# A change to a kernel

A Trainium2 kernel in Tile. Each change is traced through the code before it is run; then its result is given, and at the end why.

## The inputs

From the reference program:

~~~python
D_MODEL = 1024
BATCH = 1
SEQ = 256
DEPTH = 2
ATT_HEADS = 8
ATT_HEAD_DIM = 64
ATT_WIDTH = ATT_HEADS * ATT_HEAD_DIM
MOBA_BLOCK = 256
MOBA_TOPK = 3
MOBA_Q_CHUNK = 32
RET_HEADS = 4
RET_HEAD_DIM = 128
RET_WIDTH = RET_HEADS * RET_HEAD_DIM
RET_CHUNK = 128
ROPE_BASE = 10000.0
IN_PROJ_WIDTH = 3 * ATT_WIDTH + 4 * RET_WIDTH
D_FF = 2816
N_EXPERTS = 8
TOP_K = 2
EXPERT_D_FF = 2816
MOE_GROUP = 128
EPS = 1e-6
HEAD_DIM = 64
BLOCK_Q = 128
ROPE_THETA = 10000.0
GRID_W = 64
N_EVEN = (DEPTH + 1) // 2
N_ODD = DEPTH // 2
GMLP_GROUPS = 8
GMLP_GROUP_DIM = 64
GMLP_CHUNK = 128
GMLP_WIDTH = GMLP_GROUPS * GMLP_GROUP_DIM
DIFF_HEADS = 4
DIFF_D = 64
DIFF_V = 2 * DIFF_D
MLA_HEADS = 8
MLA_Q_RANK = 256
MLA_KV_RANK = 128
MLA_NOPE = 64
MLA_ROPE = 32
MLA_V = 64
GQA_Q_HEADS = 8
GQA_KV_HEADS = 2
GQA_GROUP = GQA_Q_HEADS // GQA_KV_HEADS
GQA_DIM = 64
EVEN_IN = 2 * GMLP_WIDTH + 2 * DIFF_HEADS * 2 * DIFF_D + DIFF_HEADS * DIFF_V
EVEN_OUT = GMLP_WIDTH + DIFF_HEADS * DIFF_V
def setup_inputs(seed=0):
    out = dict(first_inputs(seed))
    for name, value in second_inputs(seed + 1).items():
        if name != "x":
            out[name + "_2"] = value
    return out
def setup_inputs(seed=0):
    import zlib
    import numpy as np
    out = dict(_drawn_inputs(seed))
    spreads = {}
    factors = {'ret_out_g': 3.069,
     'ffn1_norm_2': 5.212,
     'ffn2_norm_2': 6.627,
     'ev_norm_2': 3.275,
     'ev_sgu_norm_2': 8.0,
     'ev_b_s_2': 7.55,
     'ev_q_norm_2': 8.0,
     'ev_k_norm_2': 8.0,
     'ev_lam_q1_2': 57.346,
     'ev_lam_k1_2': 56.753,
     'ev_lam_q2_2': 8.0,
     'ev_lam_k2_2': 5.119,
     'ev_sub_norm_2': 23.388,
     'od_norm_2': 8.0,
     'od_cq_norm_2': 8.0,
     'od_ckv_norm_2': 8.0,
     'od_mla_q_norm_2': 8.0,
     'od_mla_k_norm_2': 8.0,
     'od_gqa_q_norm_2': 8.0,
     'od_gqa_k_norm_2': 8.0}
    for name, (base, spread) in spreads.items():
        noise = np.random.default_rng([zlib.crc32(name.encode()), seed]).standard_normal(out[name].shape)
        drawn = base * np.exp(spread * noise) if base else spread * noise
        out[name] = __import__('jax').numpy.asarray(drawn.astype(out[name].dtype))
    for name, factor in factors.items():
        out[name] = (out[name] * factor).astype(out[name].dtype)
    return out
~~~

## The kernel

This version passes the check below. Parts that the changes do not touch are left out, as marked.

~~~python
import math
from contextlib import ExitStack
import numpy as np
import concourse.bass as bass
import concourse.tile as tile
from concourse import mybir
F32 = mybir.dt.float32
F32R = mybir.dt.float32r
I32 = mybir.dt.int32
U32 = mybir.dt.uint32
AF = mybir.ActivationFunctionType
ALU = mybir.AluOpType
AX = mybir.AxisListType
PSUM = bass.MemoryType.PSUM
P = 128
D = 1024
NKT = 8
DFF = 2816
NCH = DFF // 256
NFT = DFF // P
NE = 8
EPS = 1e-6
MAGIC = float(0x5F3759DF)
LAM_INIT = 0.8 - 0.6 * float(np.exp(-0.3 * 0))
class Block:
    def __init__(self, tc, a, es):
        self.tc, self.nc, self.a = tc, tc.nc, a
        nc = self.nc
        pool = lambda n, b, **k: es.enter_context(tc.tile_pool(name=n, bufs=b, **k))
        self.cp = pool("const", 1)
        self.rawp = pool("raw", 3)
        self.hip = pool("hi", 3)
        self.lop = pool("lo", 3)
        self.hp = pool("ht", 1)
        self.wk = pool("wk", 2)
        self.st = pool("st", 4)
# ... lines 37 to 42 stand in the diff
        nc.scalar.activation(self.cs, craw, AF.Silu)
        self.ones = self.const("ones", [P, P])
        self.ident = self.const("ident", [P, P])
        self.x = [self.cp.tile([P, D], F32, name=f"x{t}") for t in range(2)]
    def const(self, name, shape, src=None, pool=None):
        t = (pool or self.cp).tile(shape, F32, name=f"c_{name}")
        self.nc.scalar.dma_start(t, self.a[name] if src is None else src)
        return t
    def bcast(self, name, src, n, pool):
# ... lines 52 to 61 stand in the diff
        l = self.lop.tile([P, 2048], F32R, name="wlo", tag="wlo")[:, :n]
        nc.vector.tensor_sub(l, r, h.bitcast(F32))
        return h, l
    def split(self, h, l, src):
        self.nc.scalar.copy(h, src)
        self.nc.vector.tensor_sub(l, src, h.bitcast(F32))
    def mm3(self, out, lh, ll, rh, rl, start, stop):
        mm = self.nc.tensor.matmul
        mm(out, lh, rh, start=start, stop=False)
        mm(out, lh, rl, start=False, stop=False)
        mm(out, ll, rh, start=False, stop=stop)
    def rsqrt(self, ss, n, mean):
        nc = self.nc
        v, xh, y, d = (self.st.tile([P, n], F32, name=f"rs_{k}{n}", tag=f"rs_{k}{n}") for k in "vxyd")
        yi = self.st.tile([P, n], I32, name=f"rs_i{n}", tag=f"rs_i{n}")
        nc.vector.tensor_scalar(v, ss, 1.0 / mean, EPS, op0=ALU.mult, op1=ALU.add)
        nc.vector.tensor_scalar(yi, v.bitcast(I32), 1, None, op0=ALU.logical_shift_right)
        nc.vector.tensor_scalar(y.bitcast(I32), yi, -1.0, MAGIC, op0=ALU.mult, op1=ALU.add)
        nc.vector.tensor_scalar(xh, v, -0.5, None, op0=ALU.mult)
        for _ in range(3):
            if n == 1:
                nc.vector.scalar_tensor_tensor(d, y, xh, y, op0=ALU.mult, op1=ALU.mult)
            else:
                nc.vector.tensor_mul(d, y, y)
                nc.vector.tensor_mul(d, d, xh)
            nc.vector.scalar_tensor_tensor(y, d, 1.5, y, op0=ALU.add, op1=ALU.mult)
        return y
    def sumsq(self, src, n):
        s = self.st.tile([P, 1], F32, name="ss", tag="ss")
        junk = self.wk.tile([P, D], F32, name="junk", tag="junk", bufs=1)[:, :n]
        self.nc.scalar.activation(junk, src, AF.Square, accum_out=s)
        return s
    def group_rsqrt(self, src, groups, n):
        nc = self.nc
        sq = self.wk.tile([P, D], F32, name="junk", tag="junk", bufs=1)[:, :groups * n]
        nc.scalar.activation(sq.rearrange("p (g n) -> p g n", n=n), src, AF.Square)
        s = self.st.tile([P, groups], F32, name=f"gs{groups}", tag=f"gs{groups}")
        nc.vector.tensor_reduce(s, sq.rearrange("p (g n) -> p g n", n=n), AX.X, ALU.add)
        return self.rsqrt(s, groups, n)
    def transposed(self, src, n, out=None):
        p = self.pt.tile([P, 512], F32, name="pt", tag="pt")
        for j in range(n):
            self.nc.tensor.transpose(p[:, j * P:(j + 1) * P], src[:, j * P:(j + 1) * P], self.ident)
        return p[:, :n * P].rearrange("p (j n) -> p j n", n=P)
    def to_features(self, src, h, l, n, gain=None):
        nc = self.nc
        for g in range(0, n, 4):
            k = min(4, n - g)
            p = self.transposed(src[:, g * P:(g + k) * P], k)
            if gain is not None:
                t = self.wk.tile([P, 512], F32, name="tf", tag="tf")[:, :k * P].rearrange("p (j n) -> p j n", n=P)
                nc.vector.tensor_mul(t, p, gain[:, g:g + k].unsqueeze(2).to_broadcast([P, k, P]))
                p = t
            self.split(h[:, g:g + k], l[:, g:g + k], p)
    def features(self, t):
        return (self.hp.tile([P, NKT, P], F32R, name=f"hT{t}", tag=f"hT{t}"),
                self.hp.tile([P, NKT, P], F32R, name=f"lT{t}", tag=f"lT{t}"))
    def project(self, f, tiles, width=512, evac=None):
        for t in range(2):
            q = self.pa.tile([P, 512], F32, name="pa", tag="pa")[:, :width]
            per = NKT // len(tiles)
            for k in range(NKT):
                h, l = tiles[k // per]
                s = slice((k % per) * width, (k % per + 1) * width)
                self.mm3(q, f[t][0][:, k], f[t][1][:, k], h[:, s], l[:, s], k == 0, k == NKT - 1)
            evac(t, q)
    def out_product(self, f, src, nkt, evac, ts=(0, 1), hold=2):
        acc = {(t, c): self.pc.tile([P, 512], F32, name="acc", tag="pc") for t in ts for c in range(2)}
        n = nkt // 2
        held = []
        def part(i, t, w):
            for k in range(2):
                for c in range(2):
                    s = slice(k * D + c * 512, k * D + c * 512 + 512)
                    kt = 2 * i + k
                    self.mm3(acc[t, c], f[t][0][:, kt], f[t][1][:, kt], w[0][:, s], w[1][:, s], kt == 0, kt == nkt - 1)
        for i in range(n):
            w = self.weights(src[i])
            if i < n - hold:
                for t in ts:
                    part(i, t, w)
            else:
                held.append((i, w))
        for t in ts:
            for i, w in held:
# ... lines 147 to 159 stand in the diff
                g = self.wk.tile([P, 256], F32, name="g", tag="g")
                u = self.wk.tile([P, 256], F32, name="u", tag="u")
                if rstd is None:
                    nc.scalar.activation(g, q[:, :256], AF.Silu)
                    nc.vector.tensor_mul(u, g, q[:, 256:])
# ... lines 165 to 174 stand in the diff
    def softmax(self, s, n, kn, scale, pool, sums, mask=None):
        nc = self.nc
        e = pool.tile([P, 2, 256], F32, name="e", tag="e")[:, :n, :kn]
        m = self.st.tile([P, n], F32, name="mx", tag="mx")
        if mask is not None:
            nc.vector.scalar_tensor_tensor(e, s, scale, mask.unsqueeze(1).to_broadcast([P, n, kn]), op0=ALU.mult, op1=ALU.add)
            nc.vector.tensor_reduce(m, e, AX.X, ALU.max, negate=True)
            for j in range(n):
                nc.scalar.activation(e[:, j], e[:, j], AF.Exp, bias=m[:, j:j + 1], accum_out=sums[:, j:j + 1])
        else:
            nc.vector.tensor_reduce(m, s, AX.X, ALU.max, negate=True)
            nm = self.st.tile([P, n], F32, name="nm", tag="nm")
            nc.vector.tensor_scalar(nm, m, scale, None, op0=ALU.mult)
            for j in range(n):
                nc.scalar.activation(e[:, j], s[:, j], AF.Exp, bias=nm[:, j:j + 1], scale=scale, accum_out=sums[:, j:j + 1])
        return e
    def keys_first(self, e, n, kn, pool):
        nk = kn // P
        p = self.pt.tile([P, 512], F32, name="pt", tag="pt")
# ... lines 194 to 200 left out
    def rope(self, dst, src, tc_, ts_, heads, off, blocks, half, pool):
        nc = self.nc
        hd = off + blocks * 2 * half
        d3 = dst.rearrange("p (h d) -> p h d", h=heads)
        s3 = src.rearrange("p (h d) -> p h d", h=heads)
# ... lines 206 to 217 left out
    def gained_tables(self, cc, ss, gain, blocks, half, pool, name):
# ... lines 219 to 221 left out
        ts_ = pool.tile([P, 2, n], F32, name=f"ts_{name}")
        nc.vector.tensor_mul(tc_, cc, gain.unsqueeze(1).to_broadcast([P, 2, n]))
        for b in range(blocks):
            for i in range(2):
                a0, a1 = b * 2 * half + i * half, b * 2 * half + (1 - i) * half
# ... lines 227 to 260 stand in the diff
            self.credit -= 1
# ... lines 262 to 276 stand in the diff
            gm = gate()
            s = slice(c * 512, c * 512 + 512)
            m = self.wk.tile([P, 512], F32, name="tf", tag="tf")
            nc.vector.tensor_mul(m, p, gm[:, s])
            nc.vector.tensor_add(self.x[t][:, s], self.x[t][:, s], m)
        return evac
    def hybrid_mixer(self, l, f, gm, es):
        nc, tc, a = self.nc, self.tc, self.a
        mp = es.enter_context(tc.tile_pool(name=f"mix{l}", bufs=1))
        m2 = es.enter_context(tc.tile_pool(name=f"mixb{l}", bufs=2))
        rcc = self.const("ret_cc", [P, 2, P], pool=mp)
        rss = self.const("ret_ss", [P, 2, P], pool=mp)
        decay = self.const("decay", [P, 4, 384], pool=mp)
        mask = self.const("mask", [P, 256], pool=mp)
        gain = self.const("mix_g", [P, NKT], src=a["mix_g"][l], pool=mp)
        qT, kT, qrT, krT = (mp.tile([P, 4, 256], F32, name=f"{n}{l}") for n in ("qT", "kT", "qrT", "krT"))
        va, vr, gr = ([mp.tile([P, 512], F32, name=f"{n}{t}_{l}") for t in range(2)] for n in ("va", "vr", "gr"))
        om = [mp.tile([P, D], F32, name=f"om{t}_{l}") for t in range(2)]
        def to_T(dst):
            def evac(t, q):
                e = m2.tile([P, 512], F32, name="ev", tag="ev")
                nc.scalar.copy(e, q)
                nc.any.tensor_copy(dst[:, :, t * P:(t + 1) * P], self.transposed(e, 4))
            return evac
        def rotated(dst):
            def evac(t, q):
                e = m2.tile([P, 512], F32, name="ev", tag="ev")
                nc.scalar.copy(e, q)
                o = m2.tile([P, 512], F32, name="ro", tag="ro")
                self.rope(o, e, rcc[:, t], rss[:, t], 4, 0, 1, 64, m2)
                nc.any.tensor_copy(dst[:, :, t * P:(t + 1) * P], self.transposed(o, 4))
            return evac
        def keep(dst):
# ... lines 310 to 317 left out
        for t in range(2):
            kn = (t + 1) * P
            sums = self.st.tile([P, 8], F32, name="sums", tag="sums")
            o = self.pc.tile([P, 512], F32, name="acc", tag="pc")
            for g in range(2):
                s = [self.pc.tile([P, 512], F32, name="acc", tag="pc")[:, :2 * kn].rearrange("p (i k) -> p i k", i=2) for _ in range(2)]
# ... lines 324 to 340 left out
            nc.vector.tensor_scalar(oa, oa, r, None, op0=ALU.mult)
# ... lines 342 to 345 left out
        for h in range(4):
            p = self.pc.tile([P, 512], F32, name="acc", tag="pc")
            nc.tensor.matmul(p[:, :256], krT[:, h, :P], qrT[:, h, :], start=True, stop=True)
            nc.tensor.matmul(p[:, 256:384], krT[:, h, P:], qrT[:, h, P:], start=True, stop=True)
            s = m2.tile([P, 384], F32, name="sT", tag="sT", bufs=4)
            nc.vector.tensor_mul(s, p[:, :384], decay[:, h])
            sT.append(s)
        orr = []
        for t in range(2):
            o = self.pc.tile([P, 512], F32, name="acc", tag="pc")
            for h in range(4):
                c = slice(h * P, (h + 1) * P)
# ... lines 358 to 363 left out
            nc.scalar.copy(e, o)
# ... lines 365 to 367 left out
            orr.append(e)
        chunk(6, gate)
        mf = []
        for t in range(2):
            nc.vector.tensor_mul(om[t][:, 512:], orr[t], gr[t])
            mf.append(self.features(t))
# ... lines 374 to 415 stand in the diff
            iota = self.const("iota", [P, P], pool=mp)
            rw = self.const("router", [P, NKT, NE], pool=mp)
            hh = [mp.tile([P, D], F32R, name=f"hh{t}") for t in range(2)]
            hl = [mp.tile([P, D], F32R, name=f"hl{t}") for t in range(2)]
# ... lines 420 to 438 stand in the diff
                tile_ = lambda n, w, d=F32: mp.tile([P, w], d, name=f"{n}{t}")
                m8, i8, ix = tile_("m8", 8), tile_("i8", 8, U32), tile_("ix", 2)
                nc.vector.max(m8, lg[t])
                nc.vector.max_index(i8, m8, lg[t])
                nc.vector.tensor_copy(ix, i8[:, :2])
# ... lines 444 to 446 left out
                nc.vector.tensor_scalar(den, e2, 1.0, None, op0=ALU.add)
                nc.vector.reciprocal(den, den)
                nc.vector.tensor_mul(e2, e2, den)
                m1, m2, w = tile_("m1", 8), tile_("m2", 8), tile_("wt", 8)
                nc.vector.tensor_scalar(m1, iota[:, :NE], ix[:, 0:1], None, op0=ALU.is_equal)
                nc.vector.tensor_scalar(m2, iota[:, :NE], ix[:, 1:2], None, op0=ALU.is_equal)
                nc.vector.tensor_scalar(w, m1, den, None, op0=ALU.mult)
                nc.vector.scalar_tensor_tensor(w, m2, e2, w, op0=ALU.mult, op1=ALU.add)
                nc.vector.tensor_add(m1, m1, m2)
                mk.append(m1)
                wt.append(w)
            pos = []
            for t in range(2):
                q = self.pc.tile([P, 512], F32, name="acc", tag="pc")[:, :NE]
                if t == 1:
                    nc.tensor.matmul(q, self.ones, mk[0], start=True, stop=False)
                nc.tensor.matmul(q, tri, mk[t], start=t == 0, stop=True)
                o = mp.tile([P, NE], F32, name=f"off{t}")
                nc.vector.tensor_scalar(o, mk[t], -1000.0, 1000.0, op0=ALU.mult, op1=ALU.add)
                nc.vector.tensor_add(o, o, q)
                pos.append(o)
            q = self.pc.tile([P, 512], F32, name="acc", tag="pc")[:, :NE]
            for t in range(2):
                nc.tensor.matmul(q, self.ones, mk[t], start=t == 0, stop=t == 1)
            longest = mp.tile([P, 1], I32, name="longest")
            nc.vector.tensor_reduce(longest, q, AX.X, ALU.max)
            n_longest = nc.values_load(longest[0:1, 0:1], min_val=0, max_val=256,
                                       skip_runtime_bounds_check_because="an expert's list has no token twice, so its length is between 0 and 256")
            out = [mp.tile([P, D], F32, name=f"fo{t}") for t in range(2)]
            for t in range(2):
# ... lines 477 to 482 stand in the diff
                    o = m2.tile([P, P], F32R, name="oh", tag=f"oh{t}")
                    nc.vector.tensor_scalar(o, iota, at[t], None, op0=ALU.is_equal)
                    oh.append(o)
                p = self.pt.tile([P, 512], F32, name="pt", tag="pt")
                for t in range(2):
                    nc.tensor.transpose(p[:, t * P:(t + 1) * P], oh[t].bitcast(F32), self.ident)
# ... lines 489 to 502 stand in the diff
                yl = m2.tile([P, D], F32R, name="yl", tag="yl", bufs=1)
                def evac(t, c, p):
                    s = slice(c * 512, c * 512 + 512)
                    self.split(yh[:, s], yl[:, s], p)
                self.out_product({0: hid}, src, NFT, evac, ts=[0], hold=0)
                for t in range(2):
                    for c in range(2):
                        s = slice(c * 512, c * 512 + 512)
                        p = self.pc.tile([P, 512], F32, name="acc", tag="pc")
# ... lines 512 to 517 stand in the diff
                    for t in range(2):
                        at.append(m2.tile([P, 1], F32, name="at", tag=f"at{t}"))
                        nc.vector.tensor_scalar(at[t], pos[t][:, bass.ds(e, 1)], -float(P), None, op0=ALU.add)
                        w.append(m2.tile([P, 1], F32, name="wo", tag=f"wo{t}"))
                        nc.vector.tensor_copy(w[t], wt[t][:, bass.ds(e, 1)])
                    gu = a["moe_gu"][bass.ds(e, 1)].rearrange("a i p n -> (a i) p n")
# ... lines 524 to 539 stand in the diff
                    nc.vector.tensor_mul(out[t][:, s], out[t][:, s], self.mods[1, 5][:, s])
                    nc.vector.tensor_add(self.x[t][:, s], self.x[t][:, s], out[t][:, s])
    def final_norm(self):
        nc = self.nc
        with self.tc.tile_pool(name="fin", bufs=1) as pool:
            g = self.bcast("fin", self.a["final_norm_g"], D, pool)
            for t in range(2):
                r = self.rsqrt(self.sumsq(self.x[t], D), 1, D)
                for c in range(2):
                    s = slice(c * 512, c * 512 + 512)
                    nc.vector.scalar_tensor_tensor(self.x[t][:, s], self.x[t][:, s], r, g[:, s], op0=ALU.mult, op1=ALU.mult)
    def plain_norm(self, gain):
        f, r = [], []
        for t in range(2):
            f.append(self.features(t))
            self.to_features(self.x[t], *f[t], NKT, gain=gain)
            r.append(self.rsqrt(self.sumsq(self.x[t], D), 1, D))
        return f, r
    def gains(self, name, src, n=NKT):
        t = self.gp.tile([P, n], F32, name=f"g_{name}", tag=f"g{n}")
        self.nc.scalar.dma_start(t, src)
        return t
    def added(self, scale):
        def evac(t, c, p):
            s = slice(c * 512, c * 512 + 512)
            self.nc.vector.scalar_tensor_tensor(self.x[t][:, s], p, scale, self.x[t][:, s], op0=ALU.mult, op1=ALU.add)
        return evac
    def half_ffn(self, name, l):
# ... lines 568 to 574 stand in the diff
        r = self.group_rsqrt(src, groups, n)
        self.nc.vector.tensor_mul(d3, src.rearrange("p (g n) -> p g n", n=n), r.unsqueeze(2).to_broadcast([P, groups, n]))
    def even_mixer(self):
        nc, tc, a = self.nc, self.tc, self.a
        f, r = self.plain_norm(self.gains("ev", a["ev_norm"]))
        with ExitStack() as es:
            mp = es.enter_context(tc.tile_pool(name="ev", bufs=1))
            m2 = es.enter_context(tc.tile_pool(name="evb", bufs=2))
            gain = self.const("ev_out_g", [P, NKT], pool=mp)
            nc.vector.tensor_scalar(gain[:, 4:], gain[:, 4:], 1.0 - LAM_INIT, None, op0=ALU.mult)
            cc, ss = (self.const(f"dif_{n}", [P, 2, 64], pool=mp) for n in ("cc", "ss"))
            tabs = []
            for n in ("q", "k"):
                g = self.bcast(f"ev_{n}", a[f"ev_{n}_norm"], 64, mp)
                tabs.append(self.gained_tables(cc, ss, g, 1, 32, mp, f"ev_{n}"))
# ... lines 590 to 594 left out
            nc.vector.tensor_reduce(le, lp, AX.X, ALU.add)
# ... lines 596 to 598 left out
            nc.vector.tensor_scalar(nlam, nlam, -LAM_INIT, None, op0=ALU.add)
            sgu = self.bcast("sgu", a["ev_sgu_norm"], 512, mp)
            wsT = self.const("ev_wsT", [P, 8, P], pool=mp)
            bs = self.const("ev_bs", [P, 8], pool=mp)
            qT, kT = (mp.tile([P, 4, 256], F32, name=f"ev_{n}T") for n in "qk")
            v = [mp.tile([P, 512], F32, name=f"ev_v{t}") for t in range(2)]
            om = [mp.tile([P, D], F32, name=f"ev_om{t}") for t in range(2)]
# ... lines 606 to 620 left out
                o = self.pc.tile([P, 512], F32, name="acc", tag="pc")
                for g in range(2):
                    s = [self.pc.tile([P, 512], F32, name="acc", tag="pc").rearrange("p (i k) -> p i k", i=2) for _ in range(2)]
# ... lines 624 to 657 left out
                p = self.pc.tile([P, 512], F32, name="acc", tag="pc")
# ... lines 659 to 680 left out
    def odd_mixer(self):
        nc, tc, a = self.nc, self.tc, self.a
        f, r = self.plain_norm(self.gains("od", a["od_norm"]))
        with ExitStack() as es:
            mp = es.enter_context(tc.tile_pool(name="od", bufs=1))
            m2 = es.enter_context(tc.tile_pool(name="odb", bufs=2))
            cg = self.const("od_c_g", [P, 3], pool=mp)
            mcc, mss, acc, ass_ = (self.const(n, [P, 2, 32 if n[0] == "m" else 64], pool=mp) for n in ("mla_cc", "mla_ss", "ax_cc", "ax_ss"))
# ... lines 689 to 704 left out
            ch, cl = ([mp.tile([P, 3, P], F32R, name=f"od_c{n}{t}") for t in range(2)] for n in "hl")
            def first(t, q):
# ... lines 707 to 732 left out
                    p = self.pt.tile([P, 512], F32, name="pt", tag="pt")
# ... lines 734 to 750 left out
            for t in range(2):
                e = m2.tile([P, 768], F32, name="me", tag="me", bufs=1)
                e3 = e.rearrange("p (h d) -> p h d", d=96)
                for c in range(2):
                    q = self.pa.tile([P, 512], F32, name="pa", tag="pa")
                    s = slice(c * 512, c * 512 + 512)
                    self.mm3(q, ch[t][:, 2], cl[t][:, 2], ukv[0][:, s], ukv[1][:, s], True, True)
                    q3 = q.rearrange("p (h d) -> p h d", d=P)
                    nc.scalar.copy(e3[:, 4 * c:4 * c + 4, :64], q3[:, :, :64])
                    nc.scalar.copy(vc[t][:, c * 256:c * 256 + 256].rearrange("p (h d) -> p h d", d=64), q3[:, :, 64:])
                nc.vector.tensor_copy(e3[:, :, 64:], gv[t][:, P:].unsqueeze(1).to_broadcast([P, 8, 32]))
                heads96(e, mkT, mtab[1], t)
            self.project(f, [self.weights(a["od_w_in2"][j]) for j in range(2)], evac=second)
            for t in range(2):
                sums = self.st.tile([P, 8], F32, name="sums", tag="sums")
                o = self.pc.tile([P, 512], F32, name="acc", tag="pc")
                for g in range(4):
                    s = self.pc.tile([P, 512], F32, name="acc", tag="pc").rearrange("p (i k) -> p i k", i=2)
# ... lines 769 to 773 left out
            for t in range(2):
                sums = self.st.tile([P, 8], F32, name="sums", tag="sums")
                o = self.pc.tile([P, 512], F32, name="acc", tag="pc")
                for g in range(2):
                    s = [self.pc.tile([P, 512], F32, name="acc", tag="pc").rearrange("p (i k) -> p i k", i=2) for _ in range(2)]
                    for i in range(2):
                        for j in range(2):
                            b = slice(64 * j, 64 * j + 64)
                            nc.tensor.matmul(s[j][:, i], qT[b, 2 * g + i, t * P:(t + 1) * P], kT[b, 0, :], start=True, stop=True)
                    for j in range(2):
                        self.attend(t, s[j], 4 * j + 2 * g, 2, sums, 0.125, o, lambda h, k: gv[k][:, (h // 4) * 64:(h // 4) * 64 + 64], m2)
                self.normalized(om[t][:, 512:], o, sums)
            mf = []
            for t in range(2):
# ... lines 788 to 800 stand in the diff
        b = Block(tc, a, es)
        with ExitStack() as e1:
            b.modg = e1.enter_context(tc.tile_pool(name="modg", bufs=1))
# ... lines 804 to 809 stand in the diff
            for t in range(2):
                nc.sync.dma_start(b.x[t], a["x"][t])
            b.pump(99)
            b.first_mixer(0)
            if upto >= 1:
# ... lines 815 to 819 left out
            else:
                eab.close()
        b.gp = es.enter_context(tc.tile_pool(name="gains", bufs=2))
        steps = [b.final_norm, lambda: b.half_ffn("f1", 0), b.even_mixer, lambda: b.half_ffn("f2", 0),
                 lambda: b.half_ffn("f1", 1), b.odd_mixer, lambda: b.half_ffn("f2", 1)]
        for step in steps[:max(0, upto - 3)]:
            step()
        for t in range(2):
            nc.sync.dma_start(out[t], b.x[t])
def _rows(w, n=2):
    k, c = w.shape
    return np.ascontiguousarray(w.reshape(k // (n * P), n, P, c).transpose(0, 2, 1, 3).reshape(-1, P, n * c))
def _cols(w, width=512, per=4):
    k, c = w.shape
    w = w.reshape(k // (per * P), per, P, c // width, width)
    return np.ascontiguousarray(w.transpose(3, 0, 2, 1, 4).reshape(-1, P, per * width))
def _gate_up(g, u):
    k, f = g.shape
    return _cols(np.concatenate([g.reshape(k, f // 256, 256), u.reshape(k, f // 256, 256)], 2).reshape(k, 2 * f))
def _feat(v):
    return np.ascontiguousarray(v.reshape(-1, P).T)
def _constants():
    f = np.float32
    pos = np.arange(256, dtype=f)
# ... lines 844 to 848 left out
    def tok(v):
        return np.ascontiguousarray(v.reshape(2, P, -1).transpose(1, 0, 2).astype(f))
    c = {"ident": np.eye(P, dtype=f), "ones": np.ones((P, P), f)}
    c["tri"] = np.triu(np.ones((P, P), f), 1)
    c["iota"] = np.tile(np.arange(P, dtype=f), (P, 1))
    for name, (cc, ss) in {
        "ret": tables(pos, 64), "dif": tables(pos, 32), "mla": tables(pos, 16),
    }.items():
        c[f"{name}_cc"], c[f"{name}_ss"] = tok(cc), tok(ss)
    rc, rs = tables(pos // 64, 16)
    cc, cs = tables(pos % 64, 16)
    c["ax_cc"], c["ax_ss"] = tok(np.concatenate([rc, cc], 1)), tok(np.concatenate([rs, cs], 1))
# ... lines 861 to 867 left out
    c["decay"] = np.ascontiguousarray(dec.transpose(1, 0, 2).astype(f))
    return c
def _arrays(i):
    a = _constants()
    a["x"] = np.ascontiguousarray(i["x"].reshape(2, P, D))
# ... lines 873 to 880 stand in the diff
    a["w_in"] = np.stack([_cols(w[l]) for l in range(2)])
    a["w_out"] = np.stack([_rows(i["w_out"][l]) for l in range(2)])
    a["mix_g"] = np.stack([_feat(np.concatenate([i["att_out_g"][l], i["ret_out_g"][l]])) for l in range(2)])
    a["ffn_gu"] = _gate_up(i["ffn_w_gate"][0], i["ffn_w_up"][0])
    a["ffn_d"] = _rows(i["ffn_w_down"][0])
    a["router"] = np.ascontiguousarray(i["router_w"][0].reshape(NKT, P, NE).transpose(1, 0, 2))
    a["moe_gu"] = np.stack([_gate_up(i["moe_w_gate"][0, e], i["moe_w_up"][0, e]) for e in range(NE)])
    a["moe_d"] = np.stack([_rows(i["moe_w_down"][0, e]) for e in range(NE)])
    for n, m in (("f1", "ffn1"), ("f2", "ffn2")):
        gu, dn = i[f"{m}_w_gu_2"], i[f"{m}_w_down_2"]
        a[f"{n}_norm"] = np.stack([_feat(i[f"{m}_norm_2"][l]) for l in range(2)])
        a[f"{n}_gu"] = np.stack([_gate_up(gu[l][:, :DFF], gu[l][:, DFF:]) for l in range(2)])
        a[f"{n}_d"] = np.stack([_rows(dn[l]) for l in range(2)])
    a["ev_norm"] = _feat(i["ev_norm_2"][0])
    w = i["ev_w_in_2"][0].reshape(D, 5, 512)
    a["ev_w_in"] = _cols(w[:, [2, 3, 4, 1, 0]].reshape(D, 2560))
    a["ev_sgu_norm"] = i["ev_sgu_norm_2"].reshape(1, 512)
    a["ev_wsT"] = np.ascontiguousarray(i["ev_w_s_2"][0].transpose(2, 0, 1))
    a["ev_bs"] = np.ascontiguousarray(i["ev_b_s_2"][0].T)
    a["ev_q_norm"], a["ev_k_norm"] = i["ev_q_norm_2"], i["ev_k_norm_2"]
    a["ev_lam"] = np.concatenate([i[f"ev_lam_{n}_2"] for n in ("q1", "k1", "q2", "k2")], 1)
    a["ev_out_g"] = np.ascontiguousarray(np.concatenate([np.ones((P, 4), np.float32)] + [i["ev_sub_norm_2"].reshape(P, 1)] * 4, 1))
# ... lines 903 to 905 left out
    cq, ckv, kpe, gq, gk, gv = np.split(w, [256, 384, 416, 928, 1056], axis=1)
    a["od_w_in1"] = _cols(np.concatenate([cq, ckv, gk], 1))
    a["od_w_in2"] = _cols(gq.reshape(D, 8, 64)[:, [0, 4, 1, 5, 2, 6, 3, 7]].reshape(D, 512))
# ... lines 909 to 911 left out
    a["od_ukv"] = np.ascontiguousarray(i["od_w_ukv_2"][0])
# ... lines 913 to 932 left out
~~~

## The check

Each version is built for the chip and then run in the instruction-level simulator with its race detector on. The run must end, and the outputs must be finite and agree with the reference within bounds. A version can fail by a data race, a semaphore race, a deadlock, NaN or inf, wrong values, a read of memory that it has not written, or a refusal by the build. The simulator fills memory that was never written with NaN and refuses most reads of bytes that still belong to an earlier tile. Tile gives a tile its slot at its first write; tiles of one tag take their slots in the order in which the code first writes them, while other ready work may be reordered; a deadlock over slots is found when the kernel is built. The race detector takes semaphore waits and drains, with what follows from them, as order. Queue order serves between TensorE's matmuls and transposes, except in the row-tile case below; on another engine it does not order a compute instruction's write after an earlier compute instruction's read, whatever the distance. It also counts as data races, when nothing orders them, two engines on one PSUM bank and 32-partition quadrant, reads included; two matmuls from different row tiles of one tiling mode into one bank and quadrant; and two Pool instructions in which different Q7 cores both read or both write the same 16 partitions, the cores being counted from each operand's start partition. A wait on an engine's compute instruction covers its earlier compute instructions. Most reads of SBUF or PSUM bytes last written under another tensor's name are refused, padding included.

## Change 1, to the kernel above

~~~diff
--- before.py
+++ after.py
@@ -37,6 +37,7 @@
         self.pa = pool("pa", 2, space=PSUM)
         self.pt = pool("pt", 2, space=PSUM)
         self.pc = pool("pc", 4, space=PSUM)
+        self.rawx, self.n_raw = None, 0
         self.side, self.credit, self.rate = [], 0.0, 0.0
         craw = self.const("c", [P, NKT])
         self.cs = self.cp.tile([P, NKT], F32, name="cs")
@@ -52,10 +53,14 @@
         t = pool.tile([P, n], F32, name=f"b_{name}")
         self.nc.scalar.dma_start(t, src.partition_broadcast(P))
         return t
+    def raw(self):
+        self.n_raw += 1
+        pool = self.rawp if self.rawx is None or self.n_raw % 6 < 3 else self.rawx
+        return pool.tile([P, 2048], F32, name="raw", tag="raw")
     def weights(self, src, n=2048):
         nc = self.nc
         self.pump(self.rate)
-        r = self.rawp.tile([P, 2048], F32, name="raw", tag="raw")[:, :n]
+        r = self.raw()[:, :n]
         nc.sync.dma_start(r, src)
         h = self.hip.tile([P, 2048], F32R, name="whi", tag="whi")[:, :n]
         nc.scalar.copy(h, r)
@@ -147,13 +152,21 @@
                 part(i, t, w)
             for c in range(2):
                 evac(t, c, acc[t, c])
-    def ffn_hidden(self, f, src, ts, hid, rstd=None, between=None):
-        nc = self.nc
+    def ffn_hidden(self, f, src, ts, hid, rstd=None, lazy=False, first=()):
+        nc = self.nc
+        late = []
+        def turn(m, t, u):
+            p = self.transposed(u, 2)
+            self.split(hid[t][0][:, 2 * m:2 * m + 2], hid[t][1][:, 2 * m:2 * m + 2], p)
         for m in range(NCH):
-            w = [self.weights(src[2 * m + i]) for i in range(2)]
+            w = list(first) if m == 0 else []
+            if not lazy:
+                w += [self.weights(src[2 * m + i]) for i in range(len(w), 2)]
             for t in ts:
                 q = self.pa.tile([P, 512], F32, name="pa", tag="pa")
                 for k in range(NKT):
+                    if len(w) <= k // 4:
+                        w.append(self.weights(src[2 * m + k // 4]))
                     h, l = w[k // 4]
                     s = slice((k % 4) * 512, (k % 4 + 1) * 512)
                     self.mm3(q, f[t][0][:, k], f[t][1][:, k], h[:, s], l[:, s], k == 0, k == NKT - 1)
@@ -165,10 +178,11 @@
                 else:
                     nc.scalar.activation(g, q[:, :256], AF.Silu, scale=rstd[t])
                     nc.vector.scalar_tensor_tensor(u, q[:, 256:], rstd[t], g, op0=ALU.mult, op1=ALU.mult)
-                p = self.transposed(u, 2)
-                self.split(hid[t][0][:, 2 * m:2 * m + 2], hid[t][1][:, 2 * m:2 * m + 2], p)
-            if between is not None:
-                between(m)
+                late.append((m, t, u))
+                if len(late) > 1:
+                    turn(*late.pop(0))
+        for x in late:
+            turn(*x)
     def hidden(self, pool, t):
         return (pool.tile([P, NFT, P], F32R, name=f"AH{t}", tag=f"AH{t}"),
                 pool.tile([P, NFT, P], F32R, name=f"AL{t}", tag=f"AL{t}"))
@@ -227,34 +241,43 @@
                 nc.vector.tensor_mul(ts_[:, :, a0:a0 + half], ss[:, :, a0:a0 + half],
                                      gain[:, a1:a1 + half].unsqueeze(1).to_broadcast([P, 2, half]))
         return tc_, ts_
-    def modulation(self, l, i, out, pool, scale_gain=None):
+    def mod(self, l, i):
         nc = self.nc
         state = {}
         def step(j):
             if j == 0:
-                state["acc"] = pool.tile([P, D], F32, name="ada", tag="ada", bufs=2)
-                nc.gpsimd.memset(state["acc"], 0.0)
-                nc.scalar.dma_start(state["acc"][0:1, :], self.a["ada_b"][l, i:i + 1, :])
+                state["acc"] = self.modp.tile([P, D], F32, name="ada", tag="ada", bufs=2)
+                if i in (2, 5):
+                    nc.gpsimd.memset(state["acc"], 0.0)
+                    nc.scalar.dma_start(state["acc"][0:1, :], self.a["ada_b"][l, i:i + 1, :])
             acc = state["acc"]
-            r = self.rawp.tile([P, 2048], F32, name="raw", tag="raw")
+            r = self.raw()
             nc.sync.dma_start(r, self.a["ada_w"][l, i, j])
             for k in range(2):
                 kt = 2 * j + k
+                if kt == 0 and i not in (2, 5):
+                    nc.vector.tensor_scalar(acc, r[:, :D], self.cs[:, :1], None, op0=ALU.mult)
+                    continue
                 nc.vector.scalar_tensor_tensor(acc, r[:, k * D:(k + 1) * D], self.cs[:, kt:kt + 1], acc, op0=ALU.mult, op1=ALU.add)
             if j < 3:
                 return
-            o = out()
-            if scale_gain is not None:
-                nc.scalar.dma_start(o, scale_gain.partition_broadcast(P))
-            for c in range(2):
-                s = slice(c * 512, c * 512 + 512)
-                p = self.pt.tile([P, 512], F32, name="pt", tag="pt")
-                nc.tensor.matmul(p, self.ones, acc[:, s], start=True, stop=True)
-                if scale_gain is not None:
-                    nc.vector.scalar_tensor_tensor(o[:, s], p, 1.0, o[:, s], op0=ALU.add, op1=ALU.mult)
-                else:
+            if i in (2, 5):
+                o = self.modg.tile([P, D], F32, name=f"mod{l}_{i}", tag="mg", bufs=2)
+                for c in range(2):
+                    s = slice(c * 512, c * 512 + 512)
+                    p = self.pt.tile([P, 512], F32, name="pt", tag="pt")
+                    nc.tensor.matmul(p, self.ones, acc[:, s], start=True, stop=True)
                     nc.scalar.copy(o[:, s], p)
-        return [lambda j=j: step(j) for j in range(4)]
+            else:
+                o = self.modg.tile([P, NKT], F32, name=f"mod{l}_{i}")
+                p = self.pt.tile([P, 512], F32, name="pt", tag="pt")[:, :NKT]
+                for k in range(NKT):
+                    nc.tensor.matmul(p[:, k:k + 1], acc[:, k * P:(k + 1) * P], self.ones[:, :1], start=True, stop=True)
+                nc.vector.tensor_add(o, p, self.ada_bf[:, l, i])
+                if i in (1, 4):
+                    nc.vector.scalar_tensor_tensor(o, o, 1.0, self.norm_gf[:, l, i // 4], op0=ALU.add, op1=ALU.mult)
+            self.mods[l, i] = o
+        self.side += [lambda j=j: step(j) for j in range(4)]
     def pump(self, n):
         self.credit += n
         while self.credit >= 1 and self.side:
@@ -262,15 +285,34 @@
             self.side.pop(0)()
         if not self.side:
             self.credit = 0.0
-    def modulated_norm(self, t, am, bm, pool):
-        nc = self.nc
-        r = self.rsqrt(self.sumsq(self.x[t], D), 1, D)
-        h = pool.tile([P, D], F32, name="h", tag="h", bufs=2)
+    def normed(self, t, pool):
+        nc = self.nc
+        s2 = self.st.tile([P, 2], F32, name="ss2", tag="ss2")
         for c in range(2):
-            s = slice(c * 512, c * 512 + 512)
-            nc.vector.scalar_tensor_tensor(h[:, s], self.x[t][:, s], r, am[:, s], op0=ALU.mult, op1=ALU.mult)
-            nc.vector.tensor_add(h[:, s], h[:, s], bm[:, s])
+            junk = self.wk.tile([P, 512], F32, name="junk", tag="junk", bufs=1)
+            nc.scalar.activation(junk, self.x[t][:, c * 512:c * 512 + 512], AF.Square, accum_out=s2[:, c:c + 1])
+        s = self.st.tile([P, 1], F32, name="ss", tag="ss")
+        nc.vector.tensor_add(s, s2[:, 0:1], s2[:, 1:2])
+        r = self.rsqrt(s, 1, D)
+        h = pool.tile([P, D], F32, name=f"h{t}", tag=f"h{t}")
+        for c in range(2):
+            nc.scalar.activation(h[:, c * 512:c * 512 + 512], self.x[t][:, c * 512:c * 512 + 512], AF.Copy, scale=r)
         return h
+    def affine(self, p, g, am, bm):
+        v = self.wk.tile([P, 512], F32, name="tf", tag="tf").rearrange("p (j n) -> p j n", n=P)
+        for j in range(4):
+            k = 4 * g + j
+            self.nc.scalar.activation(v[:, j], p[:, j], AF.Identity, bias=bm[:, k:k + 1], scale=am[:, k:k + 1])
+        return v
+    def modulated_features(self, t, am, bm, pool):
+        nc = self.nc
+        x = self.normed(t, pool)
+        h, l = self.features(t)
+        for g in range(2):
+            v = self.affine(self.transposed(x[:, g * 512:g * 512 + 512], 4), g, am, bm)
+            nc.vector.tensor_copy(h[:, 4 * g:4 * g + 4], v)
+            nc.vector.tensor_sub(l[:, 4 * g:4 * g + 4], v, h[:, 4 * g:4 * g + 4].bitcast(F32))
+        return h, l
     def gated_residual(self, gate):
         nc = self.nc
         def evac(t, c, p):
@@ -374,42 +416,29 @@
             self.to_features(om[t], *mf[t], NKT, gain=gain)
         self.out_product(mf, a["w_out"][l], NKT, self.gated_residual(gm))
     def first_mixer(self, l):
-        nc, tc, a = self.nc, self.tc, self.a
-        f = []
+        tc, mods = self.tc, self.mods
         with tc.tile_pool(name=f"mh{l}", bufs=1) as hp:
-            for t in range(2):
-                h = self.modulated_norm(t, self.mods[l, 1], self.mods[l, 0], hp)
-                f.append(self.features(t))
-                self.to_features(h, *f[t], NKT)
-        if l == 0:
-            for i in (2, 4, 3):
-                self.mod(0, i)
+            f = [self.modulated_features(t, mods[l, 1], mods[l, 0], hp) for t in range(2)]
+        for i in (2, 4, 3) if l == 0 else (4, 3, 5):
+            self.mod(l, i)
         self.rate = 0.75
         with ExitStack() as es:
-            self.hybrid_mixer(l, f, lambda: self.mods[l, 2], es)
+            self.hybrid_mixer(l, f, lambda: mods[l, 2], es)
+        self.pump(99)
     def modulated_ffn(self):
-        tc, a = self.tc, self.a
-        while (0, 3) not in self.mods:
-            self.pump(1)
-        f = []
+        tc, a, mods = self.tc, self.a, self.mods
         with tc.tile_pool(name="fh", bufs=1) as hp:
-            for t in range(2):
-                h = self.modulated_norm(t, self.mods[0, 4], self.mods[0, 3], hp)
-                f.append(self.features(t))
-                self.to_features(h, *f[t], NKT)
-        for i in (1, 0):
-            self.mod(1, i)
-        self.mod(0, 5)
-        for i in (2, 4, 3, 5):
-            self.mod(1, i)
-        self.rate = 0.75
+            f = [self.modulated_features(t, mods[0, 4], mods[0, 3], hp) for t in range(2)]
+        for l, i in ((0, 5), (1, 1), (1, 0), (1, 2)):
+            self.mod(l, i)
+        self.rate = 0.6
         with tc.tile_pool(name="fhid", bufs=1) as pool:
             hid = [self.hidden(pool, t) for t in range(2)]
             self.ffn_hidden(f, a["ffn_gu"], range(2), hid)
-            self.out_product(hid, a["ffn_d"], NFT, self.gated_residual(lambda: self.mods[0, 5]))
+            self.out_product(hid, a["ffn_d"], NFT, self.gated_residual(lambda: mods[0, 5]))
     def moe(self, eab):
         nc, tc, a = self.nc, self.tc, self.a
-        self.pump(99)
+        am, bm = self.mods[1, 4], self.mods[1, 3]
         with ExitStack() as es:
             mp = es.enter_context(tc.tile_pool(name="moe", bufs=1))
             tri = self.const("tri", [P, P], pool=mp)
@@ -420,19 +449,17 @@
             lg = []
             with tc.tile_pool(name="eh", bufs=1) as hp:
                 for t in range(2):
-                    h = self.modulated_norm(t, self.mods[1, 4], self.mods[1, 3], hp)
+                    h = self.normed(t, hp)
                     q = self.pc.tile([P, 512], F32, name="acc", tag="pc")[:, :NE]
                     for g in range(2):
                         s = slice(g * 512, g * 512 + 512)
-                        p = self.transposed(h[:, s], 4)
-                        hT = hp.tile([P, 4, P], F32, name="hTf", tag="hTf", bufs=2)
-                        nc.scalar.copy(hT, p)
+                        v = self.affine(self.transposed(h[:, s], 4), g, am, bm)
                         for k in range(4):
-                            nc.tensor.matmul(q, hT[:, k], rw[:, 4 * g + k], start=g + k == 0, stop=g + k == 4)
-                        self.split(hh[t][:, s], hl[t][:, s], h[:, s])
+                            nc.tensor.matmul(q, v[:, k], rw[:, 4 * g + k], start=g + k == 0, stop=g + k == 4)
                     v = mp.tile([P, NE], F32, name=f"lg{t}")
                     nc.vector.tensor_copy(v, q)
                     lg.append(v)
+                    self.split(hh[t], hl[t], h)
             eab.close()
             mk, wt = [], []
             for t in range(2):
@@ -477,6 +504,7 @@
                 nc.gpsimd.memset(out[t], 0.0)
             ap = es.enter_context(tc.tile_pool(name="moeh", bufs=1))
             m2 = es.enter_context(tc.tile_pool(name="moe2", bufs=2))
+            self.rawx = es.enter_context(tc.tile_pool(name="rawx", bufs=3))
             def gather(at, par):
                 oh = []
                 for t in range(2):
@@ -489,14 +517,13 @@
                 ot = m2.tile([P, 256], F32R, name="ot", tag="ot")
                 nc.vector.tensor_copy(ot, p[:, :256])
                 f = self.features(par)
-                for part, dst, eng in ((hh, f[0], nc.scalar.copy), (hl, f[1], nc.vector.tensor_copy)):
-                    for g in range(2):
-                        p = self.pt.tile([P, 512], F32, name="pt", tag="pt")
-                        for k in range(4):
-                            s = slice((4 * g + k) * P, (4 * g + k + 1) * P)
-                            for t in range(2):
-                                nc.tensor.matmul(p[:, k * P:(k + 1) * P], part[t][:, s], oh[t], start=t == 0, stop=t == 1)
-                        eng(dst[:, 4 * g:4 * g + 4], p.rearrange("p (j n) -> p j n", n=P))
+                for g in range(2):
+                    p = self.pt.tile([P, 512], F32, name="pt", tag="pt").rearrange("p (j n) -> p j n", n=P)
+                    for k in range(4):
+                        s = slice((4 * g + k) * P, (4 * g + k + 1) * P)
+                        for i, (part, t) in enumerate(((hh, 0), (hh, 1), (hl, 0), (hl, 1))):
+                            nc.tensor.matmul(p[:, k], part[t][:, s], oh[t], start=i == 0, stop=i == 3)
+                    self.split(f[0][:, 4 * g:4 * g + 4], f[1][:, 4 * g:4 * g + 4], self.affine(p, g, am, bm))
                 return f, ot
             def down(src, hid, ot, w):
                 yh = m2.tile([P, D], F32R, name="yh", tag="yh", bufs=1)
@@ -512,6 +539,16 @@
                         nc.tensor.matmul(p, ot[:, t * P:(t + 1) * P], yh[:, s], start=True, stop=False)
                         nc.tensor.matmul(p, ot[:, t * P:(t + 1) * P], yl[:, s], start=False, stop=True)
                         nc.vector.scalar_tensor_tensor(out[t][:, s], p, w[t], out[t][:, s], op0=ALU.mult, op1=ALU.add)
+            nxt = gather([pos[t][:, 0:1] for t in range(2)], 0)
+            for e in range(NE):
+                f, ot = nxt
+                hid = self.hidden(ap, 0)
+                self.ffn_hidden([f], a["moe_gu"][e], [0], [hid])
+                if e + 1 < NE:
+                    nxt = gather([pos[t][:, e + 1:e + 2] for t in range(2)], (e + 1) % 2)
+                down(a["moe_d"][e], hid, ot, [wt[t][:, e:e + 1] for t in range(2)])
+            self.rawx = None
+            self.first = [self.weights(a["f1_gu"][0][i]) for i in range(2)]
             with tc.If(n_longest > P):
                 with tc.For_i(0, NE, 1) as e:
                     at, w = [], []
@@ -524,16 +561,8 @@
                     dn = a["moe_d"][bass.ds(e, 1)].rearrange("a i p n -> (a i) p n")
                     f, ot = gather(at, 0)
                     hid = self.hidden(ap, 0)
-                    self.ffn_hidden([f], gu, [0], [hid])
+                    self.ffn_hidden([f], gu, [0], [hid], lazy=True)
                     down(dn, hid, ot, w)
-            nxt = gather([pos[t][:, 0:1] for t in range(2)], 0)
-            for e in range(NE):
-                f, ot = nxt
-                hid = self.hidden(ap, e % 2)
-                self.ffn_hidden([f], a["moe_gu"][e], [0], [hid])
-                if e + 1 < NE:
-                    nxt = gather([pos[t][:, e + 1:e + 2] for t in range(2)], (e + 1) % 2)
-                down(a["moe_d"][e], hid, ot, [wt[t][:, e:e + 1] for t in range(2)])
             for t in range(2):
                 for c in range(2):
                     s = slice(c * 512, c * 512 + 512)
@@ -568,7 +597,8 @@
         f, r = self.plain_norm(self.gains(name, self.a[f"{name}_norm"][l]))
         with self.tc.tile_pool(name=f"hid_{name}{l}", bufs=1) as pool:
             hid = [self.hidden(pool, t) for t in range(2)]
-            self.ffn_hidden(f, self.a[f"{name}_gu"][l], range(2), hid, rstd=r)
+            self.ffn_hidden(f, self.a[f"{name}_gu"][l], range(2), hid, rstd=r, first=self.first)
+            self.first = ()
             self.out_product(hid, self.a[f"{name}_d"][l], NFT, self.added(0.5))
     def grouped_rms(self, dst, src, groups, n):
         d3 = dst.rearrange("p (g n) -> p g n", n=n)
@@ -788,13 +818,6 @@
                 mf.append(self.features(t))
                 self.to_features(om[t], *mf[t], NKT)
             self.out_product(mf, a["od_w_out"], NKT, self.added(1.0))
-    def mod(self, l, i):
-        g = {1: self.a["norm_mix_g"][l:l + 1, :], 4: self.a["norm_ffn_g"][l:l + 1, :]}.get(i)
-        def out():
-            tag = {0: "mB", 1: "mA", 2: "mg", 3: "mB", 4: "mA", 5: "mg"}[i]
-            self.mods[l, i] = (self.modg if tag == "mg" else self.modp).tile([P, D], F32, name=f"mod{l}_{i}", tag=tag, bufs=2 if tag == "mg" else 1)
-            return self.mods[l, i]
-        self.side += self.modulation(l, i, out, self.modp, g)
 def program(tc, a, out, upto=99):
     nc = tc.nc
     with ExitStack() as es:
@@ -804,6 +827,8 @@
             eab = ExitStack()
             b.modp = eab.enter_context(tc.tile_pool(name="modp", bufs=1, side="right"))
             b.mods = {}
+            b.ada_bf = b.const("ada_bf", [P, 2, 6, NKT], pool=b.modg)
+            b.norm_gf = b.const("norm_gf", [P, 2, 2, NKT], pool=b.modg)
             b.mod(0, 1)
             b.mod(0, 0)
             b.pump(5)
@@ -873,8 +898,8 @@
     a["c"] = _feat(i["c"][0])
     a["ada_w"] = np.ascontiguousarray(i["ada_w"].reshape(2, 4, 2, P, 6, D).transpose(0, 4, 1, 3, 2, 5).reshape(2, 6, 4, P, 2 * D))
     a["ada_b"] = np.ascontiguousarray(i["ada_b"].reshape(2, 6, D))
-    a["norm_mix_g"] = np.ascontiguousarray(i["norm_mix_g"])
-    a["norm_ffn_g"] = np.ascontiguousarray(i["norm_ffn_g"])
+    a["ada_bf"] = np.ascontiguousarray(i["ada_b"].reshape(2, 6, NKT, P).transpose(3, 0, 1, 2))
+    a["norm_gf"] = np.ascontiguousarray(np.stack([i["norm_mix_g"], i["norm_ffn_g"]], 1).reshape(2, 2, NKT, P).transpose(3, 0, 1, 2))
     pair = [0, 2, 1, 3, 4, 6, 5, 7]
     w = i["w_in"].reshape(2, D, 56, 64)
     w = w[:, :, pair + [8 + h for h in pair] + list(range(16, 56))].reshape(2, D, 3584)
~~~

### Trace

**Step 1. Diff, hunk by hunk.**
- `__init__`: adds `rawx`, `n_raw`.
- `raw()`: chooses `rawp` or `rawx` (tag `raw`, 3 slots each); `weights` uses it.
- `ffn_hidden`: options `lazy`, `first`; transposes lag by one through `late`; `between` is gone.
- `mod` replaces `modulation`: indices 0, 1, 3, 4 give `[P, 8]` feature columns in `modg`; 2 and 5 keep `[P, D]`, tag `mg`, 2 slots.
- `normed`, `affine`, `modulated_features` replace `modulated_norm`: tags `ss2`, `junk`, `h{t}`, `tf`.
- `first_mixer`, `modulated_ffn`: new side queues, `pump(99)`, rate 0.6.
- `moe`: logits through `affine`; `hh`/`hl` hold the normalized x only; pool `rawx`; one PSUM group of four per gathered column block; static experts first, `self.first` preload, then the `If` with `lazy=True`.
- `half_ffn` takes `first`; `program` and `_arrays` add `ada_bf` and `norm_gf`.

**Step 2. Modulation values.** For i=1, step 0 writes acc by `nc.vector.tensor_scalar(acc, r[:, :D], self.cs[:, :1], ...)` over all 1024 columns, so dropping the memset leaves no unwritten byte. kt=1 to 7 accumulate. Then `matmul(p[:, k:k + 1], acc[:, k * P:(k + 1) * P], self.ones[:, :1], start=True, stop=True)` has K=128, M=128, N=1 and gives the partition sum for feature k·128+m. Can the eight `start=True` in one bank harm each other? The Trainium skill's PSUM page says the flag clears written-bits, not data; none of the eight accumulates later. The bias `ada_bf[:, l, i]` is [128, 8] after `reshape(2, 6, NKT, P).transpose(3, 0, 1, 2)`. `norm_gf[:, l, i // 4]` picks mix for 1 and ffn for 4. Shapes and meaning agree.

**Step 3. Side queue timing.** Mixer 0 queues (2, 4, 3), 12 steps; `pump(99)` at its end empties the rest, so `mods[0, 4]` and `mods[0, 3]` exist for the ffn. The ffn queues 16 steps; 22 gate-up plus 11 down weight calls at 0.6 give 19.8 credits, and the 16th step comes by call 27. (0,5) is complete by call 7, before `gate()` runs. (1,1), (1,0), (1,2) therefore exist before mixer 1. Mixer 1 queues (4, 3, 5), emptied by `pump(99)` before `moe` reads `self.mods[1, 4]`. Does `lambda: mods[l, 2]` read a stale dict? It is the same object as `self.mods`.

**Step 4. Slots of `mg`.** Order of first writes: (0,2), (0,5), (1,2), (1,5), two slots. (1,2) needs (0,2), last read in mixer 0's residual; (1,5) needs (0,5), last read in the ffn's residual, ahead of mixer 1. No cycle.

**Step 5. Norm and affine.** `normed` sums two halves into `s2[:, c:c+1]`, both written before `tensor_add`. `junk` is one slot, written twice and never read; Tile orders the writes. `AF.Copy` with `scale=r` and `AF.Identity` with `[P, 1]` bias and scale fit the Trainium skill's ScalarE page: per-partition pointer operands are allowed, PSUM inputs too. Features lie on partitions after the transpose, so `am[:, k:k + 1]` is the right operand.

**Step 6. `ffn_hidden` lag.** With ts=(0,1): (0,0) is appended; (0,1) appended, then (0,0) turned; in the middle (5,0) appended, (4,1) turned; the trailing loop turns (10,1). Could `u`, 2 slots, block? When the third `u` is first written, the first has been transposed already in code order. All 22 column blocks of `hid` are written before `out_product`.

**Step 7. Router and gather.** Logits: start only at g=0,k=0; stop only at g=1,k=3. `v` in `tf` alternates two slots. The split of `h` to `hh`, `hl` stands inside the `eh` scope. In `gather`, each k runs hh0, hh1, hl0, hl1 with start at i=0 and stop at 3, and the next k's start comes after that group is done: the cleared bits belong to finished columns. Then the affine gives the modulated token.

An empty slot now holds `bm`, not zero. Does that leak into `out`? `ot` has zero rows there, since it is the transpose of `oh`; finite values times zero add nothing. This closes in `matmul(p, ot[:, t * P:(t + 1) * P], yh[:, s], ...)`.

**Step 8. Static experts.** `hid` is always `AH0/AL0`, one slot. Code order is ffn e, gather e+1, down e, ffn e+1, so the next hidden write follows the last read. Features alternate parity 0 and 1; expert 7 uses 1.

**Step 9. Preload and overflow loop.** `self.first` holds 2 of the 3 slots of `whi` and of `wlo` across the `If`. An eager pair in the loop would need two. With `lazy=True`, w0 is fetched at k=0, last read at k=3, and w1 fetched at k=4; one slot turns over. `down` uses `hold=0`, `ts=[0]`, so `part` consumes each weight before the next. `rawx` is None by then; `raw` tiles are free after each split. `pump` traces nothing, `side` being empty. Afterwards `half_ffn("f1", 0)` uses the pair as m=0, which matches `f1_gu[0][0]` and `[1]`. m=1 takes the third slot, then the first pair's. `final_norm` and `plain_norm` fetch no weights.

**Step 10. Space in `moe`, bytes per partition.** const 9280; raw, hi, lo 73728; ht 16384; wk (`junk` 4096, `tf` 4096, `g` and `u` 4096) 12288; modg 8192+384+128+256 = 8960; moe 25856 plus about 672 = 26528; AH0 and AL0 22528; moe2 12544; rawx 24576. The sum is 206816 against about 208 KiB, leaving about 6,000 for `st`. Its tags take 4×32 = 128 bytes each: `ss`, `ss2`, `sums`, `mx`, `nm`, plus five `rs_` and one `gs` per group size, near 30 tags, about 4 KiB. Remaining tags stand in lines left out, so the total is not fully provable. `modp` is closed by `eab.close()` beforehand. The printed lines fit, by about 2 KiB.

**Step 11. PSUM.** Pools stay 2+2+4 = 8 banks. New readers of `pt` and `pc` are ScalarE or VectorE; none is Pool. Tile orders same-bank pairs of two engines within a tile.

**Step 12. Weighing.** No fault follows from the printed lines. The riskiest new access is the read of `self.first` tiles after the dynamic loop, closed by `lazy=True` leaving one slot sufficient. Next is the tight space, with margin in the visible sum. The forecast is a pass, a build refusal for space being the main remaining chance.

Verdict before the run: it passes the check (chance of passing: 80 in 100).

### Result

The version deadlocked.

~~~text
DeadlockException: Deadlock detected!
Tile whi_10638 (needed by I-10553, BassTileConditionalBlock from kernel.py::552) is waiting for a slot of tag 'whi' (without tag= or offset=, a tile's tag is its name) of pool 'hi' (bufs=3); only 2 of that tag's slots are held (by whi_10543, whi_10549), but this control-flow block can't start until as many are free as its body uses.
If the tiles on a line above must be live at the same time, raise bufs= for their tag or give some of them another tag.
  line 954, in kernel: with tile.TileContext(nc) as tc:
~~~

## Trying a fix

The message says that the conditional block I-10553 cannot start: `whi_10638` needs slots of tag `whi`, pool `hi` (bufs=3), while `whi_10543` and `whi_10549` hold two. Those two are the pair of `self.first`, split just before `tc.If(n_longest > P)` and last read in `half_ffn`, after the block. One slot is free. Step 9 let one slot turn over through `lazy=True`, but the block wants at its start as many free slots as its body uses, and waiting for the pair would wait on later code. The preload line set this off; `wlo` has the same hold. The pair can take `whi` and `wlo` after the block. The raw rows may still be fetched before it, in `rawx`, whose slots the body never uses; no spare `hi` and `lo` space is then needed.

~~~diff
--- before.py
+++ after.py
@@ -548,6 +548,11 @@
                     nxt = gather([pos[t][:, e + 1:e + 2] for t in range(2)], (e + 1) % 2)
                 down(a["moe_d"][e], hid, ot, [wt[t][:, e:e + 1] for t in range(2)])
+            ahead = []
+            for i in range(2):
+                r = self.rawx.tile([P, 2048], F32, name="raw", tag="raw")
+                nc.sync.dma_start(r, a["f1_gu"][0][i])
+                ahead.append(r)
             self.rawx = None
-            self.first = [self.weights(a["f1_gu"][0][i]) for i in range(2)]
+            self.first = []
             with tc.If(n_longest > P):
                 with tc.For_i(0, NE, 1) as e:
@@ -564,4 +569,9 @@
                     self.ffn_hidden([f], gu, [0], [hid], lazy=True)
                     down(dn, hid, ot, w)
+            for r in ahead:
+                h = self.hip.tile([P, 2048], F32R, name="whi", tag="whi")
+                l = self.lop.tile([P, 2048], F32R, name="wlo", tag="wlo")
+                self.split(h, l, r)
+                self.first.append((h, l))
             for t in range(2):
                 for c in range(2):
~~~

At the `If` no `whi` or `wlo` tile outlives the block, so all three slots of each can come free. The two raw tiles held across it are in `rawx`, which has three slots and stays open until after the split. Afterwards the pair holds two slots, and `half_ffn` releases them after m=0, so m=1 can proceed. No pool grows. What remains is a second fault that the deadlock hid, in values or the tight space; a pass is likelier. Chance of passing: 80 in 100.

The patched version passed the check.

The run confirms that with no `whi` or `wlo` tile held across the `If` the build no longer deadlocks, and no second fault showed; the patched version was not run on a chip. The patch cures the fault. It gives up splitting the pair before the block; the two fetches still stand before it. `lazy=True` stays, though the kernel before the change passed with a body that fetched both weights first; no run tried that body in the patched version. The printed lines show no other place to mend.

## Why change 1 failed

The deciding rule comes from the message: a conditional block "can't start until as many are free as its body uses". The message gives no count for the body, but with one slot free it must exceed one. Before the change the `If` stood ahead of the static experts, and no weight tile fetched before it was read after it, so nothing pinned these slots across it.

On a chip. The build stops while the instructions are being ordered, so no program exists and nothing reaches a chip.

The trace in hindsight. Step 9 visited the right place and closed it wrongly: "With `lazy=True`, w0 is fetched at k=0, last read at k=3, and w1 fetched at k=4; one slot turns over." The count of live tiles follows from the code. The unchecked assumption was that a conditional block takes slots one by one, as straight-line code does.

A Tile `If` is scheduled as one unit, with nothing outside interleaved, so its demand on each tag has to be met at entry. The body takes 11 × 2 tiles in `ffn_hidden` and 11 in `out_product`, 33 from tag `whi`. Setting them beside three slots, two of them pinned from before the block to after it, would have raised the question. The kernel before the change takes the same 33 in its block and passed with the tag's three slots, so the demand at entry cannot be the count of tiles. Step 12 then repeated the same closure, "closed by `lazy=True` leaving one slot sufficient".

Step 10 left the space not fully provable; the patched version enlarges no pool and passed, so its tiles fit.

To carry over. When a change keeps tiles live across a Tile `If` whose body draws on the same tag, compare the free slots at the block's entry with the slots of that tag that the body uses, since lazy fetching inside the body need not lower the entry demand to its peak of live tiles. Fetching ahead into a pool that the body does not use, and taking the shared tag only after the block, as the patched version does, takes the held tiles out of that count.
